# A change to a kernel

A Trainium2 kernel in raw Bass. Each change is traced through the code before it is run; then its result is given, and at the end why.

## The inputs

From the reference program:

~~~python
D_MODEL = 1024
BATCH = 1
SEQ = 256
DEPTH = 2
CHUNK = 64
N_A_LAYERS = DEPTH // 2
N_B_LAYERS = DEPTH - N_A_LAYERS
MLA_HEADS = 8
Q_LORA = 384
KV_LORA = 256
NOPE_DIM = 128
ROPE_DIM = 64
V_DIM = 128
ROPE_THETA = 10000.0
Q_BLOCK = 128
B_HEADS = 16
B_HEAD_DIM = 64
LEFT_CHUNKS = 8
BAND = (LEFT_CHUNKS + 1) * CHUNK
MAX_REL = 256
REL_TABLE = MAX_REL + CHUNK
D_FF = -(-8 * D_MODEL // (3 * 256)) * 256
EPS = 1e-6
DEPTH_2 = 1
HEAD_DIM = 64
N_HEADS_MOBA = 8
N_HEADS_SB = 8
MOBA_WIDTH = N_HEADS_MOBA * HEAD_DIM
SB_WIDTH = N_HEADS_SB * HEAD_DIM
N_BRANCHES = 2
IN_WIDTH = 3 * MOBA_WIDTH + 3 * SB_WIDTH + N_BRANCHES * D_MODEL
MOBA_BLOCK = 256
MOBA_TOPK = 3
MOBA_Q_CHUNK = 16
SB_Q_BLOCK = 128
D_FF_2 = 2816
CONV_WIDTH = 3
REL_BUCKETS = 32
REL_MAX_DIST = 128
NORM_EPS = 1e-6
NEG_INF = -1e30
_drawn_inputs = setup_inputs
def setup_inputs(seed=0):
    out = dict(first_inputs(seed))
    for name, value in second_inputs(seed + 1).items():
        if name != "x":
            out[name + "_2"] = value
    return out
def setup_inputs(seed=0):
    import zlib
    import numpy as np
    out = dict(_drawn_inputs(seed))
    spreads = {}
    factors = {'b_ada_2': 3.148, 'g_mix_2': 5.045, 'rel_bias_2': 3.852, 'g_ffn_2': 2.79, 'b_conv_2': 8.0}
    for name, (base, spread) in spreads.items():
        noise = np.random.default_rng([zlib.crc32(name.encode()), seed]).standard_normal(out[name].shape)
        drawn = base * np.exp(spread * noise) if base else spread * noise
        out[name] = __import__('jax').numpy.asarray(drawn.astype(out[name].dtype))
    for name, factor in factors.items():
        out[name] = (out[name] * factor).astype(out[name].dtype)
    return out
~~~

## The kernel

This version passes the check below. Parts that the changes do not touch are left out, as marked.

~~~python
import itertools
from contextlib import ExitStack
import numpy as np
import concourse.bass as bass
from concourse import mybir
F32 = mybir.dt.float32
F32R = mybir.dt.float32r
I32 = mybir.dt.int32
ALU = mybir.AluOpType
ACT = mybir.ActivationFunctionType
T = 256
P = 128
D = 1024
FF = 2816
NF = FF // P
# ... lines 16 to 26 left out
COLS = {}
# ... lines 28 to 45 left out
        for at in range(start, start + n, PIECE):
# ... lines 47 to 58 left out
WEIGHTS = [i for i, p in enumerate(PIECES) if p[0] == "w"]
OF, COUNT = {}, {}
# ... lines 61 to 76 left out
def _soft_steps(pairs):
    pairs = list(pairs)
    for i in range(-2, len(pairs)):
        now, nxt, new = ((pairs[j:j + 1] if j >= 0 else []) for j in (i, i + 1, i + 2))
# ... lines 81 to 94 left out
def _stick_steps(pairs):
    pairs = list(pairs)
    for i in range(-2, len(pairs)):
        now, nxt, new = ((pairs[j:j + 1] if j >= 0 else []) for j in (i, i + 1, i + 2))
# ... lines 99 to 109 left out
def _mixed(units, steps, paces, pair_at, chunk_name, per=1):
    steps, ahead, at, made, credit = iter(steps), [], {}, set(), 0.0
# ... lines 112 to 120 left out
            need, tiles = ("scale", i[0]), 3
# ... lines 122 to 128 left out
        at[step] = n
# ... lines 130 to 140 left out
        at[unit] = n
# ... lines 142 to 162 left out
        self.sem, self.step, self.n, self.at = sem, step, 0, {}
    def tick(self, *events):
        self.n += self.step
        for event in events:
            self.at[event] = self.n
        return self.sem
# ... lines 169 to 171 left out
    def wait_ge(self, signal, event):
        if self.counted:
            self.reach(signal, signal.at[event])
    def wait_latest(self, signal):
        self.reach(signal, signal.n)
# ... lines 177 to 181 left out
    def wait_ge(self, *_):
        return self
    def then_inc(self, sem, n):
        return self
    def matmul(self, *_, **__):
        return self
    def transpose(self, *_, **__):
        return self
    def activation(self, *_, **__):
        return self
    def preload_act_table_set(self, *_):
        return self
    def tensor_tensor(self, *_, **__):
        return self
    def tensor_scalar(self, *_, **__):
        return self
    def scalar_tensor_tensor(self, *_, **__):
        return self
# ... lines 200 to 211 left out
def build(nc, a):
    ctx = ExitStack()
    with ctx:
        def sb(name, shape, dt=F32, scope=ctx):
            return scope.enter_context(nc.sbuf_tensor("s_" + name, shape, dt))
# ... lines 217 to 221 left out
        def signal(name, step=1):
            every.append(Signal(ctx.enter_context(nc.semaphore(name)), step))
            return every[-1]
# ... lines 225 to 227 left out
        xT = sb("xT", [P, 8, T])
        shift(960)
        hh = sb("hh", [P, 8, T], F32R)
        hl = sb("hl", [P, 8, T], F32R)
# ... lines 232 to 235 left out
        modv = sb("modv", [P, 48])
        cact = sb("cact", [P, 8])
        gs2 = sb("gs2", [P, 16])
        mask0 = sb("mask0", [P, T])
        ones = sb("ones", [P, P])
# ... lines 241 to 243 left out
        Rs = [sb(f"R{i}", [P, T + 2]) for i in range(3)]
        logs = sb("L", [P, T + 2])
        sqacc = [sb(f"sqacc{i}", [P, 2 * T]) for i in range(2)]
        tmp = [sb(f"tmp{i}", [P, T]) for i in range(7)]
        small = [sb(f"small{i}", [P, 16]) for i in range(3)]
        epsc = sb("epsc", [P, 2])
        banks = [ctx.enter_context(nc.psum_tensor(f"bank{i}", [P, 512], F32)) for i in range(8)]
        cosb, sinb, posi = adacc[:, 0:T], adacc[:, T:2 * T], adacc[:, 2 * T:3 * T].bitcast(I32)
        sqb = [yb[:, 2 * i:2 * i + 2, :] for i in range(4)]
# ... lines 253 to 266 left out
        for layer in range(3):
# ... lines 268 to 278 left out
        def col(name, j=0, n=1):
            at = COLS[name][0] + j
            return cols[:, at:at + n]
        def tile_out(name, j):
            if j == 7 and (name, "seven") in bank_of:
                return banks[bank_of[name, "seven"]][:, 0:T]
            return banks[bank_of[name, j - j % 2]][:, (j % 2) * T:(j % 2 + 1) * T]
        def pair(bank):
            return bank[:, :].rearrange("p (a b) -> p a b", a=2)
        S.gain_in, S.cols_in, S.pos_in = signal("gain_in", 16), signal("cols_in", 16), signal("pos_in", 16)
        S.x_in = [signal(f"x_in{i}", 16) for i in range(4)]
        S.relb_in, S.relm_in = signal("relb_in", 16), signal("relm_in", 16)
        S.raw_in = [signal(f"raw_in{i}", 16) for i in range(RAW)]
        S.first_in = [signal(f"first_in{i}", 16) for i in range(3)]
        S.out_stored = signal("out_stored", 16)
        S.const = signal("const_made")
        S.bias = signal("bias_made")
        S.past = signal("past_only_made")
        S.gemm = signal("product_made")
        S.sums = signal("sums_made")
        S.attn = signal("attention_product_made")
        S.hi = signal("weight_high_made")
        S.xhi = signal("x_high_made")
        S.square = signal("squares_made")
        S.rms = signal("rms_made")
        S.act_out = signal("act_evicted")
        S.soft = signal("act_softmax_made")
        S.trig = signal("act_table_made")
        S.act_tmp = signal("act_tmp_made")
        S.lo = signal("weight_low_made")
        S.ada = signal("ada_product_made")
# ... lines 310 to 315 stand in the diff
        S.rot = signal("rope_made")
        S.dve_tmp = signal("dve_tmp_made")
        S.result = signal("result_made")
        R_OF = {"x0": 0, "kv": 1, "q": 2, "y0": 0, "x1": 1, "z0": 2, "x2": 0, "y1": 1, "x3": 2, "z1": 0, "x4": 1,
                "x5": 2, "x6": 0}
        ACC_OF = {"x0": 0, "kv": 1, "q": 0, "y0": 1, "x1": 0, "z0": 1, "x2": 0, "y1": 1, "x3": 0, "z1": 1, "x5": 0,
# ... lines 322 to 324 left out
        bank_of = {}
        def sync_program(e, counted):
            q = Once(e, counted)
            e.dma_start(cols[:, 0:NFIRST], a["cols"][:, 0:NFIRST]).then_inc(S.gain_in.tick("gain"), 16)
            e.dma_start(xT[:, 0:2, :], a["xT"][:, 0:2, :]).then_inc(S.x_in[0].tick("x"), 16)
            last = {name: WEIGHTS[of[-1]] for name, of in OF.items()}
            w_of = {i: w for w, i in enumerate(WEIGHTS)}
            for i, (kind, name, at, k) in enumerate(PIECES):
# ... lines 333 to 339 left out
                if i == 0:
                    for c in range(4):
# ... lines 342 to 346 left out
                        if c in (1, 3):
                            at = slice(c + 1, c + 3)
                            e.dma_start(xT[:, at, :], a["xT"][:, at, :]).then_inc(S.x_in[(c + 1) // 2].tick("x"), 16)
                    e.dma_start(xT[:, 6:8, :], a["xT"][:, 6:8, :]).then_inc(S.x_in[3].tick("x"), 16)
# ... lines 351 to 363 left out
        def tensor_program(e, counted):
            q = Once(e, counted)
            freed = {}
            def take(b, signal, event):
                if b in freed:
                    q.wait_ge(*freed[b])
                freed[b] = (signal, event)
                return banks[b]
            def weight(name, t, n=1):
# ... lines 373 to 375 left out
                s, at = w % SPLIT, slice(c * P, (c + n) * P)
                return whi[s][:, at], wlo[s][:, at], w if c + n == PIECES[WEIGHTS[w]][3] else None
            def product(name, t, out, xh, xl, k, first, last, event=None):
# ... lines 379 to 382 left out
                if used is not None or event is not None:
                    m.then_inc(S.gemm.tick(("used", used), event), 1)
            def lead(name, m, nk, xh, xl, made, bs, by):
# ... lines 386 to 388 left out
                for k in range(nk):
                    q.wait_ge(S.xhi, (made, k))
# ... lines 391 to 395 left out
                    q.wait_ge(S.xlo, (made, k))
                    for j in range(m):
                        out = banks[bs[j // 2]][:, (j % 2) * T:(j % 2 + 1) * T]
                        hi, lo, used = weight(name, k * m + j)
                        event = (name, j - 1) if k == nk - 1 and j % 2 == 1 else None
                        last = e.matmul(out, hi, xl[:, k, :], start=False, stop=k == nk - 1, skip_group_check=True)
                        if used is not None or event is not None:
                            last.then_inc(S.gemm.tick(("used", used), event), 1)
            def tiles(name, n, m, nk, xh, xl, made, b, by, last=0, seven=None):
# ... lines 405 to 410 left out
                for j in range(m):
                    for k in range(nk):
                        q.wait_ge(S.xlo, (made, k))
                        event = (name, n) if j == m - 1 else (name, "six") if seven is not None else None
# ... lines 415 to 430 left out
            def tokens(name, g, nk, xh, xl, made, bs):
                for tb in range(2):
                    take(bs[tb], S.act_out, (name, g, tb))
                    bank_of[name, g, tb] = bs[tb]
                for k in range(nk):
                    q.wait_ge(S.xhi, (made, k))
                    for tb in range(2):
                        token_high(name, g, nk, xh, k, tb)
                    q.wait_ge(S.xlo, (made, k))
                    for tb in range(2):
                        token_low(name, g, nk, xl, k, tb)
            def sums(s, b, late=(), acc=2, columns=False):
                out = take(b, S.act_tmp, ("log", s))
                bank_of["sums", s] = b
                sq, first = sqacc[ACC_OF.get(s, 0)], True
                def summed():
                    q.wait_ge(S.square, (s, 0))
                    if (s, "sum") in S.sqsum.at or not counted:
                        q.wait_ge(S.sqsum, (s, "sum"))
                if acc and s not in ("y0", "y1"):
                    summed()
                    for half in range(acc):
                        m = e.matmul(out[:, 0:T], ones[:, :], sq[:, half * T:(half + 1) * T], start=first, stop=True,
                                     skip_group_check=True)
                        first = False
                for i, src in late:
                    q.wait_ge(S.square, (s, i))
                    m = e.matmul(out[:, 0:T], ones[:, :], src, start=first, stop=True, skip_group_check=True)
                    first = False
                if s in ("y0", "y1"):
                    summed()
                    m = e.matmul(out[:, 0:T], ones[:, :], sq[:, 0:T], start=False, stop=True, skip_group_check=True)
                if columns:
                    for b in range(2):
                        e.matmul(out[:, T + b:T + b + 1], sq[:, b * P:(b + 1) * P], ones[:, 0:1], start=True, stop=False)
                        m = e.matmul(out[:, T + b:T + b + 1], sq[:, T + b * P:T + (b + 1) * P], ones[:, 0:1],
                                     start=False, stop=True)
                m.then_inc(S.sums.tick(s), 1)
            def ada_sums(g, b):
                out = take(b, S.mod, g)
                bank_of["ada", g] = b
                q.wait_ge(S.ada, ("group", g))
                for j in range(16):
                    m = e.matmul(out[:, j:j + 64], adacc[:, j * P:(j + 1) * P], ones[:, 0:64], start=True, stop=True)
                m.then_inc(S.sums.tick(("ada", g)), 1)
            def keep_warm(n, b):
                if b in freed:
                    q.wait_ge(*freed[b])
                for _ in range(n):
                    e.matmul(banks[b][:, 0:P], ident[:, :], ones[:, :], start=True, stop=True, skip_group_check=True)
            def scores(s, p, parts, bs):
# ... lines 482 to 485 left out
                for i, heads in enumerate(parts):
                    last = i == len(parts) - 1
# ... lines 488 to 514 left out
            def out_chunk(name, t, xh, xl, made):
# ... lines 516 to 519 left out
                q.wait_ge(S.xlo, (made, "o", k))
# ... lines 521 to 565 left out
            sums("y0", 4, late=[(3, sqb[1][:, j, :]) for j in range(2)])
            keep_warm(8, 7)
            def feed_forward(layer, made, sq_late):
                g, d = f"gu{layer}", f"dn{layer}"
                lead(g, 4, 8, hh, hl, made, (5, 6), S.dve_out)
                for n in range(4, 2 * NF, 2):
                    tiles(g, n, 2, 8, hh, hl, made, (7, 1, 2, 3, 4, 5, 6)[n // 2 % 7], S.dve_out)
                    if n == 4:
                        sums({0: "x1", 1: "x3"}[layer], 0)
                    if layer == 1 and n == 32:
                        ada_sums(1, 0)
# ... lines 577 to 582 stand in the diff
                bank_of[name, 0] = 0
                for k in range(NF):
                    q.wait_ge(S.xlo, (f"p{layer}", k))
                    for j in range(2):
                        product(name, 2 * k + j, banks[0][:, j * T:(j + 1) * T], ph[layer], pl[layer], k,
                                k == 0 and j == 0, k == NF - 1, (name, 0) if k == NF - 1 and j == 1 else None)
            feed_forward(0, "h1", sqb[3])
            ada_sums(0, 6)
            for g in range(2):
                tokens("wkv_v", g, 8, hh, hl, "h2", ((5, 6), (7, 0))[g])
                if g == 0:
                    sums("x2", 4, columns=True)
            for n in (0, 2, 4, 6):
                tiles("wkv_k", n, 2, 8, hh, hl, "h2", (1, 2, 3, 5)[n // 2], S.dve_out)
            def half_parts(A, p):
                return [[(A.Q[lo:lo + 64, p, :], A.K[lo:lo + 64, p, :]) for lo in (0, 64)]]
            for step, i in _order1():
                if step == "wq1":
# ... lines 601 to 605 left out
                    product("wq1", i, banks[i // 16][:, (n % 2) * T:(n % 2 + 1) * T], qh, ql, k,
# ... lines 607 to 613 left out
                    scores("o1", i, half_parts(A1, i), (4, 5))
                elif step == "turn":
                    turn("o1", A1, *i, (5, 6)[i[1]])
                elif step == "values":
                    values("o1", A1, i, 64, A1.PT[i % 2], ("wkv_v", i // 4, 1), S.soft, ("o1", "turned", i, 1), 7)
# ... lines 619 to 630 stand in the diff
                if step in ("win_q", "win_g"):
                    n, k = i // 8, i % 8
                    if n % 2 == 0 and k == 0:
                        bank_of[step, n] = n // 2 % 3
                        take(n // 2 % 3, S.act_out, (step, n))
                    q.wait_ge(S.xlo, ("h4", k))
                    product(step, i, banks[n // 2 % 3][:, (n % 2) * T:(n % 2 + 1) * T], hh, hl, k, k == 0, k == 7,
# ... lines 638 to 644 left out
                elif step == "sticks":
# ... lines 646 to 655 left out
                    for a, (x, y) in enumerate(heads):
                        e.matmul(pair_banks[a][:, T:384], y[:, P:T], x[:, P:T], start=False, stop=True,
                                 skip_group_check=True).then_inc(S.attn.tick(("sticks", i, a)), 1)
                elif step == "sums":
                    for a in range(2):
# ... lines 661 to 663 left out
                        e.matmul(bank[:, P:T], negones[:, :], r[:, T:384], start=False, stop=False,
                                 skip_group_check=True)
                        e.matmul(bank[:, T:384], tri[:, :], r[:, T:384], start=False, stop=True,
                                 skip_group_check=True).then_inc(S.attn.tick(("sums", i, a)), 1)
# ... lines 668 to 698 left out
        def scalar_program(e, counted):
            q = Once(e, counted)
            parts = [(w, i, c) for w in range(len(WEIGHTS)) for i, c in enumerate(_hi_parts(w))]
            def hi_part(limit):
# ... lines 703 to 710 left out
                if w >= SPLIT:
                    q.wait_ge(S.gemm, ("used", w - SPLIT))
                at = slice(c0 * P, c1 * P)
                e.activation(whi[w % SPLIT][:, at], raw[p % RAW][:, at], ACT.Copy).then_inc(S.hi.tick((w, c0)), 1)
# ... lines 715 to 721 left out
            def square(s, i, src, into=None, freed=None):
                if into is None:
                    into = sqacc[ACC_OF[s]][:, :]
                    key = ("acc", ACC_OF[s])
                else:
                    key, into = ("sq", into), sqb[into]
                if key in sq_free:
                    q.wait_ge(*sq_free[key])
                sq_free[key] = freed
                e.activation(into, src, ACT.Square).then_inc(S.square.tick((s, i)), 1)
            def rms(s, w=T):
                bank = banks[bank_of["sums", s]]
                q.wait_ge(S.sums, s)
                q.wait_latest(S.rms)
                e.activation(logs[:, 0:w], bank[:, 0:w], ACT.Ln, scale=1.0 / NORM_OF.get(s, D),
                             bias=epsc[:, 0:1]).then_inc(S.act_tmp.tick(("log", s)), 1)
                q.wait_ge(S.act_tmp, ("log", s))
                e.activation(Rs[R_OF[s]][:, 0:w], logs[:, 0:w], ACT.Exp, scale=-0.5).then_inc(
                    S.rms.tick(s), 1)
# ... lines 741 to 762 left out
            def tokens_out(name, g, V, R=None):
                for tb in range(2):
                    bank = banks[bank_of[name, g, tb]]
                    q.wait_ge(S.gemm, (name, g))
                    to = V[:, tb, g * 512:(g + 1) * 512]
# ... lines 768 to 795 left out
            def last_squares(s, j, src, into):
# ... lines 797 to 799 left out
                e.activation(sqb[into][:, j, :], src, ACT.Square).then_inc(S.square.tick((s, ("six", 3)[j])), 1)
            def x_squares(s, ring):
                for i in range(4):
                    q.wait_ge(S.resid, (s, 2 * i + 1))
# ... lines 804 to 808 left out
            for k in range(8):
                q.wait_ge(S.gain_in, "gain")
                q.wait_ge(S.x_in[k // 2], "x")
                e.activation(hh[:, k, :], xT[:, k, :], ACT.Copy, scale=col("pre0", k)).then_inc(S.xhi.tick(("h0", k)), 1)
# ... lines 813 to 815 left out
            for i in range(4):
                into = sqacc[0][:, :] if i == 0 else sqv[i]
                e.activation(into, xT[:, 2 * i:2 * i + 2, :], ACT.Square).then_inc(S.square.tick(("x0", i)), 1)
# ... lines 819 to 821 left out
            e.activation(sinb, tmp[2][:, :], ACT.Sin).then_inc(S.trig.tick("sin"), 1)
            e.activation(tmp[0][:, :], tmp[2][:, :], ACT.Abs).then_inc(S.trig.tick("abs"), 1)
            q.wait_ge(S.trig, "abs")
            e.activation(cosb, tmp[0][:, :], ACT.Sin, scale=-1.0, bias=epsc[:, 1:2]).then_inc(S.trig.tick("cos"), 1)
# ... lines 826 to 828 left out
            def low_rank_high(f):
                q.wait_ge(S.dve_out, ("cq", f))
                e.activation(cqh[:, f, :], cq[:, f, :], ACT.Copy,
                             scale=col("gkv", f) if f < 2 else col("gq", f - 2)).then_inc(S.xhi.tick(("cq", f)), 1)
# ... lines 833 to 835 left out
            e.activation(sqacc[1][:, :], cq[:, 0:2, :], ACT.Square).then_inc(S.square.tick(("kv", 0)), 1)
            low_rank_high(2)
            low_rank_high(3)
            q.wait_ge(S.sums, "x0")
            e.activation(sqacc[0][:, :], cq[:, 2:4, :], ACT.Square).then_inc(S.square.tick(("q", 0)), 1)
            hi_all(_used_up("wa", 32) + SPLIT)
            low_rank_high(4)
            q.wait_ge(S.sqsum, ("x0", "sum"))
            e.activation(sqv[1][:, 0:T], cq[:, 4, :], ACT.Square).then_inc(S.square.tick(("q", 1)), 1)
# ... lines 845 to 871 left out
            def add_normed_high(s, made, gain, limit=0):
                for j in range(8):
                    if j in (2, 4):
                        hi_part(limit)
                    q.wait_ge(S.resid, (s, j))
                    e.activation(hh[:, j, :], xT[:, j, :], ACT.Copy, scale=col(gain, j)).then_inc(
                        S.xhi.tick((made, j)), 1)
            hi_part(_used_up("wo0", 64) + SPLIT)
            rms("y0")
            hi_part(_used_up("wo0", 64) + SPLIT)
            add_normed_high("x1", "h1", "fpre0", _used_up("wo0", 64) + SPLIT)
            x_squares("x1", (0, 3, 2))
            def swiglu(layer, s):
                g = f"gu{layer}"
                for n in range(NF):
# ... lines 887 to 892 stand in the diff
                    if layer == 0 and n == 0:
                        e.activation(cact[:, :], col("c", 0, 8), ACT.Silu).then_inc(S.act_tmp.tick("cact"), 1)
                    if n >= 1:
                        swiglu_high(layer, n - 1)
                swiglu_high(layer, NF - 1)
                log_tables()
            def swiglu_high(layer, n):
# ... lines 900 to 905 stand in the diff
                for t in range(16, 177, 16):
# ... lines 907 to 913 stand in the diff
            add_normed_high("x2", "h2", "kvsrc")
            x_squares("x2", (2, 1, 0))
            hi_all(_used_up("dn0", 176) + SPLIT)
            hi_all(_used_up("wkv_v", 16) + SPLIT)
            rms("x2", T + 2)
            hi_all(_used_up("wkv_v", 32) + SPLIT)
            tokens_out("wkv_v", 0, A1.V, Rs[0])
            hi_all(_used_up("wkv_v", 48) + SPLIT)
            for k in range(8):
                q.wait_ge(S.gemm, ("dn0", 6))
                e.activation(qh[:, k, :], xT[:, k, :], ACT.Copy, scale=col("pre1", k)).then_inc(S.xhi.tick(("qx", k)), 1)
            hi_all(_used_up("wkv_v", 64) + SPLIT)
            tokens_out("wkv_v", 1, A1.V, Rs[0])
            for n in (0, 2, 4, 6):
                hi_all(_used_up("wkv_k", 8 * n + 16) + SPLIT)
            for step, i in _order1():
# ... lines 930 to 936 left out
                elif step == "chunk":
                    if i == 0:
                        q.wait_ge(S.gemm, ("wkv_k", 6))
# ... lines 940 to 942 left out
            hi_part(_used_up("wo1", 64) + SPLIT)
            rms("y1")
            hi_part(_used_up("wo1", 64) + SPLIT)
            add_normed_high("x3", "h3", "fpre1", _used_up("wo1", 64) + SPLIT)
            x_squares("x3", (0, 3, 2))
# ... lines 948 to 957 stand in the diff
                    e.activation(hh[:, j, :], tmp[j % 7][:, :], ACT.Identity,
                                 bias=modv[:, s0 + j:s0 + j + 1]).then_inc(S.xhi.tick((made, j)), 1)
            modulated_high("x4", "h4", 0)
            hi_all(_used_up("dn1", 176) + SPLIT)
            for g in range(2):
                hi_all(_used_up("win_v", 32 * g + 16) + SPLIT)
                hi_all(_used_up("win_v", 32 * g + 32) + SPLIT)
                tokens_out("win_v", g, A2.V)
# ... lines 966 to 970 left out
            for step, i in _order2():
# ... lines 972 to 983 left out
                elif step == "sticks":
# ... lines 985 to 991 left out
                    e.activation(both[:, :, :], both[:, :, :], ACT.Exp, scale=-1.0).then_inc(
                        S.soft.tick(("small", i)), 1)
                    q.wait_ge(S.soft, ("small", i))
                    e.activation(both[:, :, :], both[:, :, :], ACT.Ln, bias=ones[:, 0:1]).then_inc(
                        S.soft.tick(("log", i)), 1)
                elif step == "stick":
                    for a in range(2):
                        q.wait_ge(S.dve_tmp, ("least", i, a))
                        e.activation(A2.S[i % 2][:, a, :], A2.S[i % 2][:, a, :], ACT.Exp).then_inc(
# ... lines 1001 to 1008 left out
            for n in range(8):
                hi_all(_used_up("wbr", 8 * n + 8) + SPLIT)
                q.wait_ge(S.dve_tmp, ("mix", n))
                e.activation(hh[:, n, :], tmp[n % 3][:, :], ACT.Copy).then_inc(S.xhi.tick(("mix", n)), 1)
            def x_pair_squares(s, i, ring):
                if i < 3:
                    q.wait_ge(S.resid, (s, 2 * i))
                    src = xT[:, 2 * i:2 * i + 2, :]
                    square(s, i, src, *((None, (S.sums, s)) if i == 0 else (ring[i - 1], (S.sqsum, (s, i)))))
                else:
                    for j, done in ((0, "six"), (1, 6)):
                        q.wait_ge(S.resid, (s, done))
# ... lines 1021 to 1031 left out
            def gelu_high(n):
                q.wait_ge(S.dve_tmp, ("up2", "prod", n))
                e.activation(ph[2][:, n, :], tmp[3 + n % 3][:, :], ACT.Copy).then_inc(S.xhi.tick(("p2", n)), 1)
            for n in range(NF):
                hi_all(_used_up("up2", 16 * (n + 1)) + SPLIT)
                bank = banks[bank_of["up2", 2 * n]]
                q.wait_ge(S.gemm, ("up2", 2 * n))
# ... lines 1039 to 1042 left out
                e.activation(tmp[3 + n % 3][:, :], bank[:, 0:T], ACT.Identity, scale=col("cw2", n),
                             bias=col("cb", n)).then_inc(S.act_tmp.tick(("up2", "val", n)), 1)
                if n >= 3:
                    q.wait_ge(S.dve_tmp, ("up2", "prod", n - 3))
                e.activation(tmp[n % 3][:, :], bank[:, T:2 * T], ACT.Identity, scale=col("cw2", NF + n),
                             bias=col("cb", NF + n)).then_inc(S.act_tmp.tick(("up2", "gate", n)), 1)
# ... lines 1049 to 1060 left out
        def vector_program(e, counted):
# ... lines 1062 to 1069 left out
            def lo_part(limit):
# ... lines 1071 to 1079 left out
                p, s, at = WEIGHTS[i], i % SPLIT, slice(c[0] * P, c[1] * P)
# ... lines 1081 to 1104 left out
            def ada_bias(g):
                bank = banks[bank_of["ada", g]]
                q.wait_ge(S.sums, ("ada", g))
                e.tensor_tensor(modv[:, g * 16:(g + 1) * 16], bank[:, 0:16], col("bada", g * 16, 16), ALU.add).then_inc(
                    S.mod.tick(g), 1)
            def square_sum(s, i, src, w=2 * T):
                acc = sqacc[ACC_OF[s]][:, 0:w]
                if len(src.shape) == 3:
                    acc = acc.rearrange("p (a b) -> p a b", a=2)
                q.wait_ge(S.square, (s, i))
                q.wait_latest(S.sqsum)
                e.tensor_tensor(acc, acc, src, ALU.add).then_inc(S.sqsum.tick((s, i), (s, "sum")), 1)
            def fold(s):
                acc = sqacc[ACC_OF[s]]
# ... lines 1119 to 1125 left out
            def biased(s, A, p, bias, b_signal, b_event):
# ... lines 1127 to 1130 left out
                for a in range(2):
                    bank, sc, added = banks[bank_of[s, "scores", p, a]], A.S[p % 2][:, a, :], bias(2 * p + a)
# ... lines 1133 to 1153 left out
            def chunk(s, A, p, n):
                bank = banks[bank_of[s, "values", p]]
                q.wait_ge(S.xhi, (s, p))
                to = slice(n * p, n * (p + 1))
# ... lines 1158 to 1184 left out
            def add_normed(s, name, gain, nxt, made=None, pre=None, group=None):
                R = Rs[R_OF[s]]
                q.wait_ge(S.rms, s)
                for j in range(8):
                    u = tmp[j % 7]
                    if j == 7:
                        q.wait_ge(S.resid, (nxt, 0))
                    e.scalar_tensor_tensor(out=u[:, :], in0=tile_out(name, j), scalar=col(gain, j),
                                           in1=R[:, 0:T], op0=ALU.mult, op1=ALU.mult).then_inc(
                        S.resid.tick((nxt, "u", j)), 1)
                    q.wait_ge(S.resid, (nxt, "u", j))
                    e.tensor_tensor(xT[:, j, :], xT[:, j, :], u[:, :], ALU.add).then_inc(
                        S.resid.tick((nxt, j), (name, j)), 1)
                    if j == 0 and group is not None:
                        ada_bias(group)
                    if made is not None and j >= 1:
                        low_scaled(xT[:, j - 1, :], col(pre, j - 1), hh[:, j - 1, :], hl[:, j - 1, :], made, j - 1)
                if made is not None:
                    low_scaled(xT[:, 7, :], col(pre, 7), hh[:, 7, :], hl[:, 7, :], made, 7)
# ... lines 1204 to 1236 left out
            def low_rank(f, n, j):
# ... lines 1238 to 1241 left out
                e.tensor_tensor(cq[:, f, :] if f < 5 else tmp[f - 2][:, :], src, Rs[0][:, 0:T], ALU.mult).then_inc(
# ... lines 1243 to 1300 left out
            def swiglu(layer, s):
                g, R = f"gu{layer}", Rs[R_OF[s]]
                for n in range(NF):
                    bank = banks[bank_of[g, 2 * n]]
                    q.wait_ge(S.gemm, (g, 2 * n))
                    q.wait_ge(S.rms, s)
# ... lines 1307 to 1309 left out
                    else:
                        q.wait_ge(S.resid, ({"x1": "x1", "x3": "x3"}[s], 7))
                    e.tensor_tensor(tmp[n % 3][:, :], bank[:, 0:T], R[:, 0:T], ALU.mult).then_inc(
                        S.dve_tmp.tick((g, "gate", n)), 1)
                    e.tensor_tensor(tmp[3 + n % 3][:, :], bank[:, T:2 * T], R[:, 0:T], ALU.mult).then_inc(
# ... lines 1315 to 1321 left out
                    if layer == 1 and n == 17:
                        ada_bias(1)
# ... lines 1324 to 1326 left out
            def swiglu_product(layer, n):
                g = f"gu{layer}"
                q.wait_ge(S.dve_out, (g, 2 * n))
                q.wait_ge(S.act_tmp, (g, "silu", n))
                e.tensor_tensor(tmp[3 + n % 3][:, :], tmp[3 + n % 3][:, :], tmp[n % 3][:, :], ALU.mult).then_inc(
                    S.dve_tmp.tick((g, "prod", n)), 1)
            def swiglu_low(layer, n):
# ... lines 1334 to 1339 stand in the diff
                    if t < 176:
                        lo_all(_used_up(d, t) + SPLIT)
# ... lines 1342 to 1349 stand in the diff
            for i, b in ((1, 2), (2, 1), (3, 0)):
                square_sum("x2", i, sqb[b])
            lo_all(_used_up("dn0", 176) + SPLIT)
            for t in (16, 32, 48):
                lo_all(_used_up("wkv_v", t) + SPLIT)
            for k in range(8):
                low_scaled(xT[:, k, :], col("pre1", k), qh[:, k, :], ql[:, k, :], "qx", k)
            lo_all(_used_up("wkv_v", 64) + SPLIT)
            for n in (0, 2, 4, 6):
                scaled_out("wkv_k", n, 2, Rs[0], "x2", lambda m: A1.K[:, m, :])
                lo_all(_used_up("wkv_k", 8 * n + 16) + SPLIT)
            for step, i in _order1():
                if step in ("wq1", "wo1"):
                    if i % 2 == 1:
                        lo_part(_used_up(step, i) + SPLIT)
                    if step == "wq1" and i % 16 == 15:
                        scaled_out("wq1", i // 16 * 2, 2, Rs[0], "x2", lambda m: A1.Q[:, m, :], 0.125)
                elif step == "scores":
                    biased("o1", A1, i, lambda h: bias1[:, h, :], S.bias, "relb")
                    least("o1", i, 1.0)
                elif step == "scale":
# ... lines 1371 to 1373 left out
            square_sum("y1", 1, sqb[3])
            square_sum("y1", 2, sqb[2])
            fold("y1")
            add_normed("y1", "wo1", "post1", "x3", "h3", "fpre1")
            lo_all(_used_up("wo1", 64) + SPLIT)
            for i, b in ((1, 0), (2, 3), (3, 2)):
                square_sum("x3", i, sqb[b])
# ... lines 1381 to 1413 stand in the diff
            for n in (0, 2, 4, 6):
                lo_all(_used_up("win_k", 8 * n + 16) + SPLIT)
            for step, i in _order2():
                if step in ("win_q", "win_g"):
                    if i % 2 == 1:
                        lo_part(_used_up(step, i) + SPLIT)
                elif step == "scores":
                    biased("o2", A2, i, lambda h: bias2[:, h, :], S.bias, "relm")
                    least("o2", i, 1.0)
                elif step == "scale":
                    normal("o2", A2, i)
                elif step == "sticks":
                    q.wait_ge(S.attn, ("sums", i - 2, 1) if i >= 6 else ("o2", "values", i - 2))
# ... lines 1427 to 1430 left out
                elif step == "keep":
                    for a in range(2):
                        r = A2.PT[i % 2][:, a, :]
                        q.wait_ge(S.soft, ("log", i))
                        q.wait_ge(S.dve_tmp, ("most", i, a))
                        e.tensor_tensor(r, A2.S[i % 2][:, a, :], r, ALU.add).then_inc(S.dve_tmp.tick(("keep", i, a)), 1)
                elif step == "sums":
                    for a in range(2):
                        bank = banks[bank_of["sticks", i, a]]
                        q.wait_ge(S.attn, ("sums", i, a))
# ... lines 1441 to 1444 left out
            def mixed_low(n):
                q.wait_ge(S.xhi, ("mix", n))
                e.tensor_tensor(hl[:, n, :], tmp[n % 3][:, :], hh[:, n, :].bitcast(F32), ALU.subtract).then_inc(
                    S.xlo.tick(("mix", n)), 1)
            lo_all(_used_up("win_g", 128) + SPLIT)
            for n in range(8):
                u, v = tmp[n % 3], tmp[3 + n % 3]
                bank = banks[bank_of["wbr", n]]
                q.wait_ge(S.gemm, ("wbr", n))
# ... lines 1454 to 1457 left out
                e.tensor_tensor(v[:, :], bank[:, T:2 * T], gates2[:, n * T:(n + 1) * T], ALU.mult).then_inc(
# ... lines 1459 to 1462 left out
                e.tensor_tensor(u[:, :], u[:, :], v[:, :], ALU.add).then_inc(S.dve_tmp.tick(("mix", n)), 1)
                lo_all(_used_up("wbr", 8 * n + 8) + SPLIT)
            mixed_low(7)
            def add_gated(name, s, n, gate0):
                for j in range(2):
                    if j == 1 or n < 6:
                        q.wait_ge(S.gemm, (name, n))
                    else:
                        q.wait_ge(S.gemm, (name, "six"))
# ... lines 1472 to 1474 left out
                    if j == 1:
                        i.then_inc(S.resid.tick((s, n), (name, n)), 1)
                    elif n == 6:
                        i.then_inc(S.resid.tick((s, "six")), 1)
# ... lines 1479 to 1488 left out
            q.wait_ge(S.resid, ("x5", 6))
# ... lines 1490 to 1492 left out
            def gelu_product(n):
                q.wait_ge(S.dve_out, ("up2", 2 * n))
                q.wait_ge(S.act_tmp, ("up2", "gelu", n))
                e.tensor_tensor(tmp[3 + n % 3][:, :], tmp[3 + n % 3][:, :], tmp[n % 3][:, :], ALU.mult).then_inc(
# ... lines 1497 to 1676 left out
~~~

## The check

Each version is built for the chip and then run in the instruction-level simulator with its race detector on. The run must end, and the outputs must be finite and agree with the reference within bounds. A version can fail by a data race, a semaphore race, a deadlock, NaN or inf, wrong values, a read of memory that it has not written, or a refusal by the build. The simulator fills memory that was never written with NaN and refuses most reads of bytes that still belong to an earlier tile.

## Change 1, to the kernel above

~~~diff
--- before.py
+++ after.py
@@ -310,6 +310,7 @@
         S.mod = signal("modulation_made")
         S.xlo = signal("x_low_made")
         S.sqsum = signal("square_sum_made")
+        S.cross = signal("cross_term_made")
         S.dve_out = signal("dve_evicted")
         S.resid = signal("residual_made")
         S.score = signal("biased_scores_made")
@@ -577,6 +578,11 @@
                 lead_dn(d, layer)
                 for n in (2, 4, 6):
                     tiles(d, n, 2, NF, ph[layer], pl[layer], f"p{layer}", n // 2, S.resid, 1, 7 if n == 6 else None)
+                if layer == 1:
+                    for b, acc, event in ((5, tmp[2], ("yg", "sum")), (6, tmp[0], ("xy", "sum"))):
+                        take(b, S.cross, {5: "squared", 6: "doubled"}[b])
+                        q.wait_ge(S.cross, event)
+                        e.matmul(banks[b][:, 0:T], ones[:, :], acc[:, :], start=True, stop=False, skip_group_check=True)
                 sums(f"z{layer}", 4, late=[("six", sq_late[:, 0, :]), (3, sq_late[:, 1, :])], acc=1)
             def lead_dn(name, layer):
                 take(0, S.resid, (name, 1))
@@ -619,12 +625,15 @@
             sums("y1", 4, late=[(3, sqb[1][:, j, :]) for j in range(2)])
             keep_warm(8, 7)
             feed_forward(1, "h3", sqb[3])
-            ada_sums(2, 6)
-            keep_warm(12, 4)
-            sums("x4", 5, late=[(i, sqb[i][:, j, :]) for i in range(4) for j in range(2)], acc=0)
-            keep_warm(6, 4)
+            for b, last, signal_, of in ((5, (tmp[3], tmp[5]), S.square, "yg"), (6, (tmp[4], tmp[6]), S.cross, "xy")):
+                for j in (6, 7):
+                    q.wait_ge(signal_, (of, j))
+                    m = e.matmul(banks[b][:, 0:T], ones[:, :], last[j - 6][:, :], start=False, stop=j == 7,
+                                 skip_group_check=True)
+                m.then_inc(S.sums.tick(of), 1)
+            ada_sums(2, 4)
             for g in range(2):
-                tokens("win_v", g, 8, hh, hl, "h4", ((6, 4), (7, 0))[g])
+                tokens("win_v", g, 8, hh, hl, "h4", ((6, 5), (7, 0))[g])
             for n in (0, 2, 4, 6):
                 tiles("win_k", n, 2, 8, hh, hl, "h4", (1, 2, 3, 5)[n // 2], S.act_out)
             for step, i in _order2():
@@ -887,6 +896,9 @@
                     hi_all(_used_up(g, 16 * (n + 1)) + SPLIT)
                     if n == 0:
                         hi_all(_used_up(g, 32) + SPLIT)
+                        if layer == 1:
+                            q.wait_ge(S.sums, s)
+                            e.activation(Rs[R_OF["x4"]][:, 0:T], banks[bank_of["sums", s]][:, 0:T], ACT.Copy)
                         rms(s)
                     q.wait_ge(S.dve_tmp, (g, "gate", n))
                     e.activation(tmp[n % 3][:, :], tmp[n % 3][:, :], ACT.Silu).then_inc(S.act_tmp.tick((g, "silu", n)), 1)
@@ -900,6 +912,13 @@
                 q.wait_ge(S.dve_tmp, (f"gu{layer}", "prod", n))
                 e.activation(ph[layer][:, n, :], tmp[3 + n % 3][:, :], ACT.Copy).then_inc(
                     S.xhi.tick((f"p{layer}", n)), 1)
+            def new_squares(n, t):
+                for j in (2 * n, 2 * n + 1) if n < 3 else (6,) if t == 160 else (7,):
+                    if j >= 2:
+                        q.wait_ge(S.cross, ("yg", min(j - 2 - j % 2, 4)))
+                    to = tmp[2 if j == 0 else 3 if j == 1 or j % 2 == 0 else 5]
+                    e.activation(to[:, :], tile_out("dn1", j), ACT.Square, scale=col("fpost1", j)).then_inc(
+                        S.square.tick(("yg", j)), 1)
             def down(layer, s, ring):
                 d = f"dn{layer}"
                 squares = y_squares(s, d, ring)
@@ -907,7 +926,9 @@
                     if t < 176:
                         hi_all(_used_up(d, t) + SPLIT)
                     if t // 44 > (t - 16) // 44 or t == 160:
-                        next(squares)
+                        n = next(squares)
+                        if layer == 1:
+                            new_squares(n, t)
             swiglu(0, "x1")
             down(0, "z0", (1, 0, 3))
             rms("z0")
@@ -948,10 +969,12 @@
             swiglu(1, "x3")
             down(1, "z1", (1, 0, 3))
             rms("z1")
-            for i in range(4):
-                q.wait_ge(S.resid, ("x4", 2 * i + 1))
-                square("x4", i, xT[:, 2 * i:2 * i + 2, :], i, (S.sums, "x4"))
-            rms("x4")
+            q.wait_ge(S.cross, "x4")
+            q.wait_latest(S.rms)
+            e.activation(logs[:, 0:T], tmp[1][:, :], ACT.Ln, scale=1.0 / D, bias=epsc[:, 0:1]).then_inc(
+                S.act_tmp.tick(("log", "x4")), 1)
+            q.wait_ge(S.act_tmp, ("log", "x4"))
+            e.activation(Rs[R_OF["x4"]][:, 0:T], logs[:, 0:T], ACT.Exp, scale=-0.5).then_inc(S.rms.tick("x4"), 1)
             def modulated_high(s, made, s0):
                 for j in range(8):
                     q.wait_ge(S.dve_tmp, (made, j))
@@ -1334,6 +1357,27 @@
                 q.wait_ge(S.xhi, (f"p{layer}", n))
                 e.tensor_tensor(pl[layer][:, n, :], tmp[3 + n % 3][:, :], ph[layer][:, n, :].bitcast(F32),
                                 ALU.subtract).then_inc(S.xlo.tick((f"p{layer}", n)), 1)
+            def cross_term(j, to, done):
+                q.wait_ge(S.gemm, ("dn1", done))
+                e.scalar_tensor_tensor(out=to[:, :], in0=tile_out("dn1", j), scalar=col("fpost1", j), in1=xT[:, j, :],
+                                       op0=ALU.mult, op1=ALU.mult).then_inc(S.cross.tick(("xy", j)), 1)
+            def new_terms(n):
+                for j in (2 * n, 2 * n + 1):
+                    if j >= 2:
+                        q.wait_latest(S.cross)
+                    cross_term(j, tmp[0 if j == 0 else 1], 2 * n)
+                    if j > 0:
+                        q.wait_ge(S.cross, ("xy", j))
+                        e.tensor_tensor(tmp[0][:, :], tmp[0][:, :], tmp[1][:, :], ALU.add).then_inc(
+                            S.cross.tick(("xy", "sum")), 1)
+                for j in (2 * n, 2 * n + 1):
+                    if j > 0:
+                        q.wait_ge(S.square, ("yg", j))
+                        if j > 1:
+                            q.wait_latest(S.cross)
+                        new = tmp[3 if j == 1 or j % 2 == 0 else 5]
+                        e.tensor_tensor(tmp[2][:, :], tmp[2][:, :], new[:, :], ALU.add).then_inc(
+                            S.cross.tick(("yg", "sum"), *((("yg", 2 * n),) if j % 2 == 1 else ())), 1)
             def down(layer, s, ring):
                 d = f"dn{layer}"
                 for t in range(16, 177, 16):
@@ -1342,8 +1386,13 @@
                     n = t // 44 - 1
                     if n > (t - 16) // 44 - 1 and n in (1, 2):
                         square_sum(s, n, sqb[ring[n - 1]])
+                    if layer == 1 and n > (t - 16) // 44 - 1 and n < 3:
+                        new_terms(n)
                     if t == 160:
                         fold(s)
+                if layer == 1:
+                    cross_term(6, tmp[4], "six")
+                    cross_term(7, tmp[6], 6)
             swiglu(0, "x1")
             down(0, "z0", (1, 0))
             add_normed("z0", "dn0", "fpost0", "x2", "h2", "kvsrc", 0)
@@ -1381,33 +1430,60 @@
             lo_all(_used_up("gu1", 16) + SPLIT)
             swiglu(1, "x3")
             down(1, "z1", (1, 0))
-            add_normed("z1", "dn1", "fpost1", "x4")
-            ada_bias(2)
-            for g in range(3):
-                q.wait_ge(S.mod, g)
-            e.scalar_tensor_tensor(out=gs2[:, 0:8], in0=modv[:, 8:16], scalar=1.0, in1=col("gmix", 0, 8), op0=ALU.add,
-                                   op1=ALU.mult)
-            e.scalar_tensor_tensor(out=gs2[:, 8:16], in0=modv[:, 32:40], scalar=1.0, in1=col("gffn", 0, 8), op0=ALU.add,
-                                   op1=ALU.mult).then_inc(S.mod.tick("gains"), 1)
-            def modulated(s, made, g0, s0):
+            def second_gains(at, scale, gain, event):
+                e.scalar_tensor_tensor(out=gs2[:, at:at + 8], in0=modv[:, scale:scale + 8], scalar=1.0,
+                                       in1=col(gain, 0, 8), op0=ALU.add, op1=ALU.mult).then_inc(S.mod.tick(event), 1)
+            q.wait_ge(S.mod, 0)
+            second_gains(0, 8, "gmix", "gains")
+            R, total = Rs[R_OF["z1"]], tmp[1]
+            q.wait_ge(S.rms, "z1")
+            q.wait_ge(S.sums, "yg")
+            e.tensor_tensor(total[:, :], banks[5][:, 0:T], R[:, 0:T], ALU.mult).then_inc(S.cross.tick("squared"), 1)
+            q.wait_ge(S.sums, "xy")
+            q.wait_ge(S.cross, "squared")
+            e.scalar_tensor_tensor(out=total[:, :], in0=banks[6][:, 0:T], scalar=2.0, in1=total[:, :], op0=ALU.mult,
+                                   op1=ALU.add).then_inc(S.cross.tick("doubled"), 1)
+            q.wait_ge(S.cross, "doubled")
+            e.tensor_tensor(total[:, :], total[:, :], R[:, 0:T], ALU.mult).then_inc(S.cross.tick("times R"), 1)
+            q.wait_ge(S.cross, "times R")
+            e.tensor_tensor(total[:, :], total[:, :], Rs[R_OF["x4"]][:, 0:T], ALU.add).then_inc(S.cross.tick("added"), 1)
+            q.wait_ge(S.cross, "added")
+            e.tensor_scalar(total[:, :], total[:, :], 0.0, None, ALU.max).then_inc(S.cross.tick("x4"), 1)
+            def x4_tile(j):
+                u = sqb[0][:, j % 2, :]
+                if j >= 2:
+                    q.wait_ge(S.resid, ("x4", j - 2))
+                e.scalar_tensor_tensor(out=u, in0=tile_out("dn1", j), scalar=col("fpost1", j), in1=R[:, 0:T],
+                                       op0=ALU.mult, op1=ALU.mult).then_inc(S.resid.tick(("x4", "u", j)), 1)
+                q.wait_ge(S.resid, ("x4", "u", j))
+                e.tensor_tensor(xT[:, j, :], xT[:, j, :], u, ALU.add).then_inc(S.resid.tick(("x4", j), ("dn1", j)), 1)
+            x4_tile(0)
+            def modulated(s, made, g0, s0, more=None):
                 R = Rs[R_OF[s]]
                 q.wait_ge(S.rms, s)
-                q.wait_ge(S.mod, "gains")
+                q.wait_ge(S.mod, "gains" if g0 == 0 else "second gains")
                 for j in range(9):
                     if j < 8:
+                        if more is not None:
+                            q.wait_ge(S.resid, (s, j))
                         if j == 7:
                             q.wait_ge(S.xlo, (made, 0))
                         e.scalar_tensor_tensor(out=tmp[j % 7][:, :], in0=xT[:, j, :], scalar=gs2[:, g0 + j:g0 + j + 1],
                                                in1=R[:, 0:T], op0=ALU.mult, op1=ALU.mult).then_inc(
                             S.dve_tmp.tick((made, j)), 1)
+                        if more is not None and j < 7:
+                            more(j + 1)
                     if j >= 1:
                         i = j - 1
                         q.wait_ge(S.xhi, (made, i))
                         e.scalar_tensor_tensor(out=hl[:, i, :], in0=tmp[i % 7][:, :], scalar=modv[:, s0 + i:s0 + i + 1],
                                                in1=hh[:, i, :].bitcast(F32), op0=ALU.add, op1=ALU.subtract).then_inc(
                             S.xlo.tick((made, i)), 1)
-            q.wait_ge(S.resid, ("x4", 7))
-            modulated("x4", "h4", 0, 0)
+            modulated("x4", "h4", 0, 0, x4_tile)
+            ada_bias(2)
+            for g in (1, 2):
+                q.wait_ge(S.mod, g)
+            second_gains(8, 32, "gffn", "second gains")
             lo_all(_used_up("dn1", 176) + SPLIT)
             for t in (16, 32, 48, 64):
                 lo_all(_used_up("win_v", t) + SPLIT)
~~~

### Trace

1. The hunks in order.
 - New semaphore `S.cross`.
 - Tensor, `feed_forward(1)`: banks 5 and 6 are taken, and a ones-matmul of `tmp[2]` and one of `tmp[0]` open two groups before `sums("z1", 4)`.
 - Tensor, after it: tiles 6 and 7 (`tmp[3]`, `tmp[5]`; `tmp[4]`, `tmp[6]`) close the groups. `ada_sums(2)` moves to bank 4, `sums("x4")` goes, and `win_v` group 0 uses banks 6 and 5.
 - Scalar: copies the x3 sums bank into `Rs[1]`; `new_squares` writes `tmp[2]`, `tmp[3]`, `tmp[5]`; the x4 rms comes from `tmp[1]`.
 - Vector: `cross_term`, `new_terms`, the total in `tmp[1]`, `x4_tile` through `sqb[0]`, and split gains.

2. The algebra. x4 = x3 + y·g·R, so sum x4² = sum x3² + 2R·sum(x3·y·g) + R²·sum(y·g)². The vector code forms (A·R + 2B)·R + C, clamps at 0, and the scalar engine takes Ln with scale 1/D. `new_squares` gives (g·y)² through `scale=col`. C is the sum of squares of x3 in bank 0, copied before `rms("x3")`. `R_OF` gives x4 slot 1 and x3 slot 2. The formula is right.

3. Does `Rs[1]` still have a reader at the copy? Its earlier holder is y1, read by vector in `add_normed("y1")`. The scalar copy follows `add_normed_high("x3")`, which waited on `S.resid ("x3", 7)`. Those vector products complete before tick ("x3",7) on the in-order semaphore, each being waited through ("x3","u",j). The copy carries no increment. Its vector reader `Rs[1]` at "added" waits for `S.rms "z1"`, a later scalar event, and `S.cross`. Completion of the copy follows from in-order scalar completion of later incrementing instructions. Unincremented instructions before an incremented one occur in passing code too: the old `gs2[:, 0:8]` write had no increment, its reader waited on the following instruction's "gains". The scalar write of `Rs[1]` by Exp later follows the same chain through cross "x4". The copy holds bank 0, whose freeing event is ("log","x3"), emitted by a later scalar instruction. Closed.

4. First trip, tiles 0 and 1. Scalar at t=48 (48//44=1 > 32//44=0) squares tiles 0 and 1 into `tmp[2]` and `tmp[3]`. These were SwiGLU buffers: `tmp[n%3]` and `tmp[3+n%3]`, n up to 21. n=21 uses `tmp[0]`, `tmp[3]`; n=20 uses `tmp[2]`, `tmp[5]`; n=19 uses `tmp[1]`, `tmp[4]`. Does scalar overwrite `tmp[3]` while vector's `swiglu_low(1, 21)` reads it (xlo ("p1",21))? Tiles 0 and 1 of dn1 are complete only after all k, and the tensor engine waited on `S.xlo ("p1", k)`. Scalar's `y_squares` waits on the dn1 gemm presumably (left out), which implies xlo 21. `new_squares` follows `next(squares)` of tiles (0,1), so the gemm wait stands ahead. Closed; `tmp[2]` was last read by vector product 20, before that.

5. Vector at n=0: at t=48, `n = 48//44-1 = 0`, previous −1, so `new_terms(0)` runs. `cross_term(0, tmp[0], 0)` writes `tmp[0]`; readers were its own product 21, ordered through prod, scalar and xlo. `cross_term(1, tmp[1], 0)`; then wait ("xy",1), and add `tmp[0] += tmp[1]`. ("xy",0) ticks earlier, covered by the larger count. Then j=1: square 1 waited, `tmp[2] += tmp[3]`; square 0 ticks earlier on the same semaphore. Event ("yg",0) is set.

6. Middle trip. n=1 on scalar: j=2 waits ("yg", min(0,4)=0), writes `tmp[3]`; j=3 waits ("yg", 3−2−1=0), writes `tmp[5]`. n=2: j=4 waits ("yg",2), writes `tmp[3]`; j=5 ("yg", 5−2−1=2), writes `tmp[5]`. Vector at n=1 (t=96: 96//44=2, 80//44=1): j=2 waits latest cross, writes `tmp[1]`, whose last read came before the tick just passed. Adds `tmp[3]`, `tmp[5]`. Event ("yg",2) at j=3. n=2 at t=144 (3 versus 128//44=2). ("yg",4) at j=5. n=1 adds at j=2 wait latest cross, covering the preceding `tmp[2]` write. Good.

7. Last trip. Scalar at t=160: j=6 waits ("yg", min(4,4)), writes `tmp[3]`. At t=176: 176//44=4 > 160//44=3, j=7: min(7−2−1,4)=4, writes `tmp[5]`. Vector at t=176: n=3, `n<3` false. Vector n at 160: 160//44−1=2, previous 144//44−1=2, no repeat. The `square_sum` condition stands. Tile 6 is ("dn1","six") and tile 7 needs ("dn1",6). Does `tile_out("dn1", 6)` exist for scalar j=6? `y_squares` waits on these events before `last_squares`. Tile 7 goes to bank 7 by `seven`. `cross_term(6, tmp[4], "six")` : `tmp[4]` was last used by SwiGLU n=19; `tmp[6]` by add_normed, both long read.

8. Is there a deadlock? Tensor, before `sums("z1")`, waits on cross ("yg","sum"). `at` holds the last value of a repeated event, provided the vector program has been counted; that final sum needs squares 0..5 and gemm 4, all earlier on tensor than tile 6's group. Scalar squares 4,5 sit at t=144, needing weights only `_used_up(...)+SPLIT`. All dn1 tiles 6,7 are already issued by tensor, in order before this, so no cycle. `sums("z1")` needs six and 3 squares and fold: no cycle. The closing matmuls wait on square 6,7 and cross ("xy",6),(7), ticked by vector at the end of `down`. Vector then waits for rms z1, fine.

9. Operand dtype and race of `("xy","sum")`: its final tick precedes the last yg sums; tensor reads `tmp[0]` after. `tmp[0]` is next written by `modulated` j=0, after rms x4, hence after bank sums. Closed.
 `tmp[1]` total: last read at the n=2 xy add, same engine, and `wait_latest` afterwards in the yg adds; the first total write waits on sums.
 `modulated` j=1 overwrites `tmp[1]`: scalar Ln read it before rms x4. j=2..6 write `tmp[2..6]`, read by tensor before `S.sums "yg"` and `"xy"`. Closed.

10. Banks. take(5) and take(6) wait their previous dve_out of gu1: n=42 gives (7,1,2,3,4,5,6)[0]=7, n=40 is bank 6, n=38 bank 5. dn1: banks 0, 1, 2, 3, 7 and the z1 sums on 4. No overlap. `freed[5]` = cross "squared", `freed[6]` = "doubled". `ada_sums(2,4)` frees on ("log","z1") then `S.mod` 2. Here it waits `S.ada ("group",2)`. win_v group 0 takes 6 and 5. Group 1 takes 7 and 0, freed by resid of dn1 tiles, now ticked inside `modulated`. win_k takes 1, 2, 3, 5; bank 5 is freed by act_out (win_v,0,1), and scalar evicts it in `tokens_out`.

11. Does win_v group 0 deadlock with bank 4? Order2's first user of 4 waits S.mod 2, ticked by vector after `modulated`. `ada_bias(2)` waits `S.sums ("ada",2)`, tensor before win_v. Fine. Event pairing for sums: "yg" then "xy" tick in order.

12. `x4_tile` writes `sqb[0]`, which aliases `yb` and held y squares for z1: the ring (1,0,3). Vector's `square_sum` for n=2 read `sqb[0]` at t=144, with a tick on `S.sqsum`, and fold follows; tensor's z1 sums waits on it. Rms z1 therefore orders it. x4_tile 0 needs no wait. `x4_tile(j)` for j≥2 waits ("x4", j−2), the last reader of that half. Does tile j overwrite `xT` while scalar needs it? x3 high and squares finished earlier; `cross_term` reads are earlier in vector, ticked and passed by "xy" waits. `x4_tile` for tile 0 follows. `modulated` waits resid (x4,j) before reading.

13. Later users of `sqb[0..3]` formerly written by x4 squares: `sq_free` keyed entries held (S.sums,"x4"). Removing them leaves previous events such as (S.sqsum,("z1",2)) or (S.sums,"z1"). A later writer of `sqb[1]` to `sqb[3]`, probably x5 squares on scalar, waits for resid x5, far past the x4 tiles. `yb` may be reused in lines left out. `("x4",7)` wait: `modulated` j=7 waits (x4,7) on vector itself.

14. `gs2` and `modv`. "gains" needs mod 0 (scale columns 8:16 in group 0, shift 0:8). Scalar's bias `modv[:, 0:8]`: group 0 written in `add_normed("z0")`, and scalar waits dve_tmp later than that. Second gains use 32:40, group 2, after wait mod 2. Later scalar readers of modv 16:24 (gate) are vector. `modulated` with g0=8 waits "second gains". Adds `hl` for j: xlo (made,0) wait at j=7 protects `tmp[0]` reuse. Good.

15. PSUM conflicts: bank 5 accumulates by tensor at tiles 6 and 7 while vector reads only after sums yg. Scalar and vector reading the same dn1 bank together is a possible hazard: `new_squares` (scalar) reads tile j from banks 0..3 or 7 while vector `cross_term` reads the same bank, ordered only by gemm. For n=0, scalar's `y_squares` and both `new_squares` reads of bank 0 and vector's `cross_term(0)`, `cross_term(1)` on bank 0 wait merely for gemm ("dn1",0). No cross event orders scalar's read of tile 0 against vector's `cross_term(0)`: `S.square ("yg",1)` is waited only after both cross terms. The Trainium skill's PSUM page says ScalarE and VectorE reading one bank × quadrant at once raise `PSUM_COLLISION`, read against read included. In the old code, vector read dn1 tiles only after rms z1, so after the squares. Other passing code: in gu layers, the readers of the product banks are vector only; the qh copies read SBUF.

16. Would the times meet? Both sides start at the gemm event with weight splits between. Scalar does y-square then two more; vector does lo parts and `square_sum`. For tile 7, `cross_term(7)` and scalar's squares of bank 7 both trigger on gemm ("dn1",6). Nothing orders them on any schedule. The check counts a bank conflict among the races when unordered.

17. Weighing. Arithmetic, slots, tmp reuse and semaphore counts close. The open fault is the unordered scalar and vector reads of the same dn1 banks. Whether the check flags read against read is the remaining doubt. The forecast is a PSUM bank conflict, met at `cross_term(0)` beside the squares of dn1 tiles 0 and 1.

Verdict before the run: it fails with a data race (chance of passing: 45 in 100).

### Result

The version failed with a data race.

~~~text
PsumBankConflict: PSUM bank conflict (core 0): DVE READ(bank0) and the earlier Activation READ(bank0) both use PSUM bank 0, partitions 0-31, and nothing orders them: the earlier instruction is Activation instruction #425 and engine DVE is only synchronized with Activation instructions through #422.
Prior Instruction I-9305 : ACT Activation out=[dt.float32@s_tmp3_set:[[256, 128], [1, 256]]] in=[dt.float32@bank0_set+256:[[512, 128], [1, 256]], 0, dt.float32@s_cols_set+58:[[334, 128], [1, 1]], 0] func=ActivationFunctionType.Square  update:S[squares_made]++1
Current Instruction I-11347 : DVE TensorScalarPtr wait:S[product_made]>=110 out=[dt.float32@s_tmp0_set:[[256, 128], [1, 256]]] in=[dt.float32@bank0_set:[[512, 128], [1, 256]], dt.float32@s_cols_set+57:[[334, 128], [1, 1]], dt.float32@s_xT_set:[[2048, 128], [1, 256]]] op0=AluOpType.mult reverse0=False op1=AluOpType.mult reverse1=False apply_transpose=False is_tensor_scalar_addr=False is_scalar_tensor_tensor=True is_tensor_tensor_scan=False negate_second_output=False  update:S[cross_term_made]++1
~~~

## Trying a fix

Step 15 found it: Activation #425 is the `new_squares` read of tile 1 into `tmp[3]`; the DVE reader is `cross_term(0)` into `tmp[0]`, waiting only `product_made` 110. The repair needs the pair's last square waited before either cross term, and likewise for tiles 6 and 7.

~~~diff
--- before.py
+++ after.py
@@ -1360,4 +1360,5 @@
             def cross_term(j, to, done):
                 q.wait_ge(S.gemm, ("dn1", done))
+                q.wait_ge(S.square, ("yg", j | 1))
                 e.scalar_tensor_tensor(out=to[:, :], in0=tile_out("dn1", j), scalar=col("fpost1", j), in1=xT[:, j, :],
                                        op0=ALU.mult, op1=ALU.mult).then_inc(S.cross.tick(("xy", j)), 1)
~~~

`j | 1` names the odd tile of each pair, so both cross terms follow every scalar square of their bank; tiles 6 and 7 wait for square 7. Scalar waits only for `yg` events of earlier trips, never for this pair's `xy`, so no cycle arises. The remaining risk is a fault hidden later, such as the unincremented copy into `Rs[1]`, an alias of `sqb[0]`, or the bounds on the x4 norm computed by expansion. Chance of passing: 77 in 100.

The patched version passed the check.

The run confirms that the added square wait closes the bank conflict and that no other fault shows; the patched version was not run on a chip. The patch cures the fault. Tile 6 waits for square 7 through `j | 1`, though its bank is 3 and tile 7's is 7: so for tile 6 the try's "likewise" asks for more than the bank needs: square 6 would suffice. "Scalar waits only for `yg` events" misses `q.wait_ge(S.cross, "x4")`, which follows square 7 and makes no cycle.

## Why change 1 failed

The rule comes from the message, and the Trainium skill's PSUM page agrees: two engines on one bank × quadrant at once raise `PSUM_COLLISION`, and colliding reads mostly return wrong data. Before the change VectorE reached the dn1 tiles only behind `S.rms` "z1", hence behind ScalarE's squares. A chip would be harmed whenever the streams overlap (not run).

The trace in hindsight. The forecast was right. Step 15 decided it, with the square wait placed after both cross terms. Step 16's "Nothing orders them on any schedule", said of tile 7, is also right: there is no ordering edge, although on some schedules the reads need not overlap. The result settles step 17's doubt: the check does flag read against read. Step 4's "presumably (left out)", step 7 on `last_squares` and step 13's "probably x5 squares" rested on left-out lines or a guess. The patched version, which passed, leaves those lines alone.

To carry over. When a change makes one engine read or write a PSUM bank × quadrant that another engine also uses, look for an order between the two accesses, in either direction: the later access must stand behind a wait, direct or through other waits, from which the earlier one's completion follows. A shared wait on the matmul that filled the bank orders neither reader against the other.
